# A change to a kernel

A Trainium2 kernel in Tile. Each change is traced through the code before it is run; then its result is given, and at the end why.

## The inputs

From the reference program:

~~~python
D_MODEL = 2048
BATCH = 1
SEQ = 256
DEPTH = 1
CHUNK = 64
D_BRANCH = D_MODEL // 2
HEAD_DIM = 64
RWKV_HEADS = D_BRANCH // HEAD_DIM
ATTN_HEADS = D_BRANCH // HEAD_DIM
LORA_DECAY = 64
LORA_ICLR = 64
DECAY_SCALE = 0.606531
PAST_CHUNKS = 8
PAST = PAST_CHUNKS * CHUNK
BAND = (PAST_CHUNKS + 1) * CHUNK
REL_CLIP = 256
N_BRANCH = 2
NORM_EPS = 1e-6
GN_EPS = 64e-5
IN_SIZES = (D_BRANCH,) * 8 + (D_MODEL,) * 2
D_IN = sum(IN_SIZES)
kernel_name = "hybrid_rwkv7_chunkattn_gated_block"
_first_inputs = setup_inputs
_narrow_inputs = setup_inputs
~~~

The reference program's inputs, by name, type and shape:

~~~text
x: float32 [1, 256, 2048]
pre_norm_g: float32 [1, 2048]
post_norm_g: float32 [1, 2048]
w_in: float32 [1, 2048, 12288]
mu_rkv: float32 [1, 3, 1024]
mu_wa: float32 [1, 2, 2048]
w0: float32 [1, 1024]
w1: float32 [1, 2048, 64]
w2: float32 [1, 64, 1024]
a0: float32 [1, 1024]
a1: float32 [1, 2048, 64]
a2: float32 [1, 64, 1024]
k_k: float32 [1, 1024]
k_a: float32 [1, 1024]
r_k: float32 [1, 16, 64]
ln_x_g: float32 [1, 1024]
ln_x_b: float32 [1, 1024]
rel_bias: float32 [1, 16, 513]
w_branch_rwkv: float32 [1, 1024, 2048]
w_branch_attn: float32 [1, 1024, 2048]
b_merge: float32 [1, 2, 2048]
w_out: float32 [1, 2048, 2048]
~~~

## The kernel

This version passes the check below. Parts that the changes do not touch are left out, as marked.

~~~python
from collections import deque
from contextlib import ExitStack
import concourse.bass as bass
import concourse.tile as tile
from concourse import mybir
from concourse.masks import make_identity
from concourse._compat import with_exitstack
F32 = mybir.dt.float32
F32R = mybir.dt.float32r
AF = mybir.ActivationFunctionType
ALU = mybir.AluOpType
AX = mybir.AxisListType
PSUM = bass.MemoryType.PSUM
DRAM = bass.MemoryType.DRAM
QF = 2
QB = 2
BQ = 2
BD = 1
NR = 3
NH = 4
NL = 4
ZI = 6
NWARM = 11
FIRST = ((0, 1), (1, 1), (2, 2))
ORDER = "q0 r2 v0 z0 v1 r6 r0 z2 q2 q4 q6 z4 r4 z6"
P = 128
D = 2048
DB = 1024
T = 256
C = 64
KT = D // P
KB = DB // P
DECAY = 0.606531
NORM_EPS = 1e-6
GN_EPS = 64e-5
V_PRE, V_MUW, V_MUA = 0, 16, 32
V_MUR, V_MUK, V_MUV = 48, 56, 64
V_A0, V_KK, V_KA, V_RK, V_LG, V_LB = 72, 80, 88, 96, 104, 112
NV = 120
H_A0, H_KA = 0, 8
O_R, O_K, O_V, O_ZR, O_Q, O_KA, O_VA, O_ZA, O_MR, O_MA = (
    0, 1024, 2048, 3072, 4096, 5120, 6144, 7168, 8192, 10240)
@with_exitstack
def kernel_body(ctx: ExitStack, tc, x, xt, vecs, w_in, wa1, w2, a2, w0, rel, w_br, w_ba, w_out, post_g, bm, out):
    nc = tc.nc
    PE, ACT, DVE, POOL = nc.tensor, nc.scalar, nc.vector, nc.gpsimd
    cp = ctx.enter_context(tc.tile_pool(name="cp", bufs=1))
    st = ctx.enter_context(tc.tile_pool(name="st", bufs=3))
    bg = ctx.enter_context(tc.tile_pool(name="bg", bufs=1))
    tp = ctx.enter_context(tc.tile_pool(name="tp", bufs=2))
    pm = ctx.enter_context(tc.tile_pool(name="pm", bufs=2, space=PSUM))
    ps = ctx.enter_context(tc.tile_pool(name="ps", bufs=4, space=PSUM))
    dr = ctx.enter_context(tc.tile_pool(name="dr", bufs=2, space=DRAM))
    def small(name):
        return ps.tile([P, 512], F32, tag="sm", name=name)
    def col(t, o):
        return t[:, o:o + 1]
    ahead = {}
    def queue(ins, go=True):
        e = ins.ins.engine
        if go and e in ahead:
            tc.add_manual_dep(ins.ins, ahead[e].name, mybir.DependencyInfo(
                mybir.DependencyClass.NoSync, mybir.DependencyReason.DATA), reason="queue")
        if go:
            ahead[e] = ins.ins
    def split(h, l, src, go=False):
        queue(ACT.activation(h, src, AF.Copy), go)
        queue(DVE.tensor_tensor(l, src, h.bitcast(F32), op=ALU.subtract), go)
    def w_tile(nm):
        return st.tile([P, 4, 256], F32, tag="raw", name=f"raw_{nm}", bufs=NR)
    def w_load(src, k0, c0, nm):
        t = w_tile(nm)
        nc.sync.dma_start(t, src[k0 * P:(k0 + 4) * P, c0:c0 + 256].rearrange("(k p) c -> p k c", p=P))
        return t
    def wide_chunks(src, c0, nm):
        def load(g):
            t = w_tile(f"{nm}{g}")
            nc.sync.dma_start(t.rearrange("p k c -> p (k c)").rearrange("p (k c) -> p k c", k=2),
                              src[g * 256:(g + 1) * 256, c0:c0 + 512].rearrange("(k p) c -> p k c", p=P))
            return t
        return [lambda g=g: load(g) for g in range(src.shape[0] // 256)]
    def chunks(src, ktiles, c0, nm):
        return [lambda g=g: w_load(src, g * 4, c0, f"{nm}{g}") for g in range(ktiles // 4)]
    vt = cp.tile([P, NV], F32, name="vt")
    nc.scalar.dma_start(vt, vecs)
    raw8 = bg.tile([P, 8, 4, 256], F32, tag="hth", name="raw8")
    hn = []
    hr = [bg.tile([P, n, 2, T], F32R, tag=t, name=f"hr_{t}") for t, n in (("A", 8), ("yrl", 4), ("yrh", 4))]
    xT = [bg.tile([P, 8, T], F32, tag=t, name=f"xT_{t}") for t in ("UV", "R")]
    xs2 = bg.tile([P, 4, T], F32, tag="bon", name="xs2")
    warm = cp.tile([P, 2], F32, name="warm")
    DVE.memset(warm, 1.0)
    ACT.activation(warm[:, 0:1], warm[:, 1:2], AF.Sqrt)
    wo = tp.tile([P, P], F32, tag="kk", name="wo")
# ... lines 95 to 98 left out
    def h_raw(k):
        t = hr[0][:, k] if k < 8 else hr[1 + (k - 8) // 4][:, k % 4]
        return t[:, 0, :], t[:, 1, :]
    def h_norm(k):
        return hn[0][:, k]
    def first_raw(g):
        def f(wh, wl):
            xg = xT[g // 2][:, (g % 2) * 4:(g % 2) * 4 + 4, :]
            raw = raw8[:, 2 * g]
            for k, n in FIRST if g == 0 else ((0, 4),):
                rows = slice((4 * g + k) * P, (4 * g + k + n) * P)
                queue(nc.sync.dma_start(xg[:, k:k + n, :], xt[rows, :].rearrange("(k p) t -> p k t", p=P)))
                queue((nc.sync if g else nc.scalar).dma_start(raw[:, k:k + n, :], w_in[rows, O_K:O_K + 256].rearrange("(k p) c -> p k c", p=P)))
            for k, n in FIRST if g == 0 else ((0, 4),):
                for i in range(k, k + n):
                    kk = 4 * g + i
                    hk = h_raw(kk)
                    queue(ACT.activation(hk[0], xg[:, i, :], AF.Copy, scale=col(vt, V_PRE + kk)), not g)
                    queue(DVE.scalar_tensor_tensor(hk[1], xg[:, i, :], col(vt, V_PRE + kk), hk[0].bitcast(F32),
                                                   op0=ALU.mult, op1=ALU.subtract), not g)
                split(wh[:, k:k + n, :], wl[:, k:k + n, :], raw[:, k:k + n, :], not g)
        f.whole = True
        return f
    def second_raw(g):
        def f(wh, wl):
            raw = raw8[:, 2 * g + 1]
            queue(nc.sync.dma_start(raw, w_in[g * 512:(g + 1) * 512, O_R:O_R + 256].rearrange("(k p) c -> p k c", p=P)))
            split(wh, wl, raw, not g)
            xg = xT[g // 2][:, (g % 2) * 4:(g % 2) * 4 + 4, :]
            if g == 0:
                queue(ACT.activation(xs2, xg, AF.Square))
            else:
                sq = bg.tile([P, 4, T], F32, tag=("v", "s", "v")[g - 1], name=f"xsq{g}")
                ACT.activation(sq, xg, AF.Square)
                DVE.tensor_tensor(xs2, xs2, sq, op=ALU.add)
        f.whole = True
        return f
    ident = cp.tile([P, P], F32, name="ident")
    make_identity(nc, ident)
    rones = tp.tile([P, 2, T], F32, tag="zs", name="rones", bufs=1)
    ones = rones[:, 1, 0:P]
    POOL.memset(ones, 1.0)
    onesb = cp.tile([P, P], F32, name="onesb")
# ... lines 142 to 144 left out
    onesr = cp.tile([P, P], F32R, name="onesr")
    DVE.tensor_copy(onesr, onesb)
    cen = cp.tile([P, P], F32, name="cen")
    DVE.scalar_tensor_tensor(cen, onesb, -1.0 / 64.0, ident, op0=ALU.mult, op1=ALU.add)
    eps = cp.tile([P, 3], F32, name="eps")
# ... lines 150 to 152 left out
    cum = cp.tile([P, 2, 65], F32, name="cum")
# ... lines 154 to 160 left out
    msk = cp.tile([P, 2, C], F32, name="msk")
    mtmp = tp.tile([P, 2, C], F32, tag="ta", name="mtmp")
# ... lines 163 to 166 left out
    m16 = cp.tile([P, C], F32, name="m16")
    POOL.memset(m16, 0.0)
    mt2 = tp.tile([P, C], F32, tag="ta", name="mt2")
# ... lines 170 to 175 left out
            POOL.affine_select(v, v, pattern=[[0, 16]], compare_op=ALU.is_ge, fill=0.0, base=o + b + 31, channel_multiplier=-1)
    DVE.tensor_copy(m16[64:128], mt2[64:128])
    om = cp.tile([P, 24], F32, name="om")
    DVE.tensor_scalar(om, vt[:, V_MUR:V_MUR + 24], -1.0, 1.0, op0=ALU.mult, op1=ALU.add)
    hv = cp.tile([P, 16], F32, name="hv")
    for o, v in ((H_A0, V_A0), (H_KA, V_KA)):
        DVE.tensor_scalar_mul(hv[:, o:o + 8], vt[:, v:v + 8], 0.5)
    side, back = deque(), deque()
    def step(d, n):
        while n > 0 and d:
            try:
                next(d[0])
                n -= 1
            except StopIteration:
                d.popleft()
    def pump(n):
        nonlocal turn
        turn += 1
        step(side, n)
        if turn % BD == 0:
            step(back, BQ)
    def drain():
        step(side, 10 ** 9)
        step(back, 10 ** 9)
    turn = 0
    plan = []
    def product(nm, raws, act, token_major, done=None, quota=1, before=None, wide=False, first=False):
        plan.append(dict(nm=nm, raws=raws, act=act, tm=token_major, done=done, quota=quota, before=before, wide=wide, first=first))
    def project(nm, c0, done, token_major=False, quota=1, **kw):
        product(nm, chunks(w_in, KT, c0, nm), kw.pop("act", h_norm), token_major, done, quota, **kw)
    def matmuls(acc, q, m, kk, k, wh, wl, first, last):
        a = q["act"](kk)
        ms = slice(m * P, (m + 1) * P)
        o = acc[:, m, 0:256]
        pair = not isinstance(a, tuple)
        if q["wide"]:
            wh, wl = (t.rearrange("p k c -> p (k c)").rearrange("p (k c) -> p k c", k=2) for t in (wh, wl))
# ... lines 213 to 218 left out
        else:
            ops = ((o, wh[:, k, ms], a[0]), (o, wh[:, k, ms], a[1]), (o, wl[:, k, ms], a[0]))
        for n, (d, u, v) in enumerate(ops):
            PE.matmul(d, u, v, start=first and n == 0, stop=last and n == len(ops) - 1)
    def run_plan():
        steps = [(q, g) for g in range(4) for q in plan[:2]] + [(q, g) for q in plan[2:] for g in range(len(q["raws"]))]
        parts = {}
        def prepare(n):
            q, g = steps[n]
            if q is plan[-1] and g == len(q["raws"]) - 1:
                wh = bg.tile([P, 4, 256], F32R, tag="v", name="wh_last")
                wl = bg.tile([P, 4, 256], F32R, tag="bon", name="wl_last")
            else:
                wh, wl = (st.tile([P, 4, 256], F32R, tag=t, name=f"{t}_{q['nm']}{g}", bufs=n) for t, n in (("wh", NH), ("wl", NL)))
# ... lines 233 to 235 left out
            else:
                split(wh, wl, raw())
            parts[n] = (wh, wl)
        ready = 0
        for n, (q, g) in enumerate(steps):
            while ready < len(steps) and ready <= n + 2:
                prepare(ready)
                ready += 1
            if g == 0:
                if q["before"]:
                    q["before"]()
                if q["first"]:
                    q["acc"] = small(f"acc_{q['nm']}").rearrange("p (m t) -> p m t", m=2)
                else:
                    q["acc"] = pm.tile([P, 2, 512], F32, tag="mm", name=f"acc_{q['nm']}")
            acc = q["acc"]
            ng = len(q["raws"])
            if q is plan[-1]:
                if g == ng - 1:
                    for m in range(2):
                        o = acc if not m else small("acc_last").unsqueeze(1).to_broadcast([P, 2, 512])
                        for kk in range(4 * ng):
                            matmuls(o, q, m, kk, kk % 4, *parts[n - ng + 1 + kk // 4], kk == 0, kk == 4 * ng - 1)
                        q["done"](o, m)
            elif q["wide"]:
                for m in range(2):
                    for k in range(2):
                        kk = 2 * g + k
                        matmuls(acc, q, m, kk, k, *parts[n], kk == 0, kk == 2 * ng - 1)
            else:
                if isinstance(q["act"](0), tuple) or q["tm"]:
                    cuts = [range(k, k + i) for k, i in FIRST] if n == 0 else (range(4),)
                else:
                    cuts = ()
                    wh, wl = parts[n]
                    for low in range(2):
                        for m in range(2):
                            for k in range(4):
                                a = q["act"](4 * g + k)
                                ms = slice(m * P, (m + 1) * P)
                                if low:
                                    PE.matmul(acc[:, m, 0:256], wl[:, k, ms], a[:, 0, :], start=False, stop=g == ng - 1 and k == 3)
                                else:
                                    PE.matmul(acc[:, m, :], wh[:, k, ms], a.rearrange("p n t -> p (n t)"), start=g == 0 and k == 0, stop=False)
                for ks in cuts:
                    for m in range(2):
                        for k in ks:
                            kk = 4 * g + k
                            one = q["first"]
                            matmuls(acc, q, m, kk, k, *parts[n], kk == 0 and (m == 0 or not one), kk == 4 * ng - 1 and (m == 1 or not one))
            if q is not plan[-1]:
                pump(q["quota"])
                if g == ng - 1 and q["done"]:
                    q["done"](acc)
    rbc = rones[:, 0, :]
    rb2 = rbc.unsqueeze(1).to_broadcast([P, 2, T])
    def norm_factor():
        DVE.tensor_tensor(xs2[:, 0:2, :], xs2[:, 0:2, :], xs2[:, 2:4, :], op=ALU.add)
        DVE.tensor_tensor(xs2[:, 0, :], xs2[:, 0, :], xs2[:, 1, :], op=ALU.add)
        pb = small("rb")
        PE.matmul(pb[:, :T], ones, xs2[:, 0, :], start=True, stop=True)
        ACT.activation(rbc, pb[:, :T], AF.Sqrt, scale=1.0 / D, bias=eps[:, 0:1])
        DVE.reciprocal(rbc, rbc)
    def normalise():
        hn.append(bg.tile([P, KT, 2, T], F32R, tag="hth", name="hn"))
        for g in range(4):
            xg = xT[g // 2][:, (g % 2) * 4:(g % 2) * 4 + 4, :]
            hg = hn[0][:, 4 * g:4 * g + 4]
            for i in range(4):
                DVE.scalar_tensor_tensor(xg[:, i, :], xg[:, i, :], col(vt, V_PRE + 4 * g + i), rbc, op0=ALU.mult, op1=ALU.mult)
            split(hg[:, :, 0, :], hg[:, :, 1, :], xg)
            yield
        RA.append(bg.tile([P, 2 * DB], F32, tag="R", name="RA"))
        nc.sync.dma_start(RA[0][64:128, DB:2 * DB], a2)
        POOL.memset(RA[0][0:64, DB:2 * DB], 0.0)
    def take(out, acc, raw=False):
        if raw:
            DVE.tensor_tensor(out, acc[:, :, 0:256], rb2, op=ALU.mult)
        else:
            ACT.activation(out, acc[:, :, 256:512], AF.Copy)
            DVE.tensor_tensor(out, acc[:, :, 0:256], out, op=ALU.add)
    w2e = bg.tile([65, DB], F32, tag="w2", name="w2e")
    RA = []
    zw = cp.tile([65, T], F32, name="zw")
    za = cp.tile([P, T], F32, name="za")
# ... lines 321 to 323 left out
    def lora_weights(q):
        if not q:
            ab = bg.tile([P, 8, 256], F32, tag="AB1", name="lab0")
            lab.extend((ab[:, 0:4], ab[:, 4:8]))
        else:
            lab.extend(bg.tile([P, 4, 256], F32, tag=t, name=f"lab_{t}") for t in ("Y", "s"))
        for g in (2 * q, 2 * q + 1):
            queue(nc.sync.dma_start(lab[g][:, :, 0:128], wa1[g * 512:(g + 1) * 512, :].rearrange("(k p) c -> p k c", p=P)))
    def lora_raw(g):
        def f(wh, wl):
            ab = lab[g]
            for n, o in ((0, V_MUW), (1, V_MUA)):
                mu = vt[:, o + 4 * g:o + 4 * g + 4].unsqueeze(2).to_broadcast([P, 4, 64])
                DVE.tensor_tensor(ab[:, :, 128 + 64 * n:192 + 64 * n], ab[:, :, 64 * n:64 * n + 64], mu, op=ALU.mult)
            split(wh, wl, ab)
        f.whole = True
        return f
    def lora_done(acc):
        sh = tp.tile([P, 2, T + 1], F32, tag="xs", name="lsh", bufs=2)
        POOL.memset(sh[:, :, 0:1], 0.0)
        take(sh[:, :, 1:T + 1], acc, True)
        t = tp.tile([P, T], F32, tag="ta", name="lz")
        DVE.tensor_tensor(t, sh[:, 0, 1:T + 1], sh[:, 1, 1:T + 1], op=ALU.subtract)
        DVE.tensor_tensor(t[0:64], t[0:64], sh[0:64, 1, 0:T], op=ALU.add)
        DVE.tensor_tensor(za[64:128], t[64:128], sh[64:128, 1, 0:T], op=ALU.add)
        ACT.activation(zw[0:64, :], t[0:64], AF.Tanh)
    yrt = []
    def yr(j):
        return yrt[0][:, j] if j < 4 else yrt[j // 2 - 1][:, j % 2]
    G = [None, None]
    HS = (slice(0, 64), slice(64, 128))
    SB = cp.tile([P, 4, 2, C], F32, name="SB")
    POOL.memset(SB, 0.0)
    def group_new(g):
        d = {}
        d["AB"] = [bg.tile([P, 2, 4, 4, C], F32, tag=(("AB0", "AB1"), ("yrl", "yrh"))[g][q], name=f"AB{g}{q}") for q in range(2)]
        d["v"] = bg.tile([P, 4, T], F32, tag="v", name=f"v{g}")
        d["bon"] = bg.tile([P, 4, T], F32, tag="bon", name=f"bon{g}")
        d["f"] = bg.tile([P, 4, 4], F32, tag="f", name=f"f{g}", bufs=2)
        d["s"] = bg.tile([P, 2, 512], F32, tag="s", name=f"s{g}")
        d["k"], d["r"] = {}, {}
        return d
    def group_decay(g):
        d = G[g]
        for i in range(2):
            p = small(f"lw{g}{i}")
            PE.matmul(p, zw[0:65, i * P:(i + 1) * P], w2e[0:65, g * 512:(g + 1) * 512], start=True, stop=True)
            ACT.activation(d["s"][:, i, :], p, AF.Tanh, scale=0.5)
            DVE.tensor_scalar(d["s"][:, i, :], d["s"][:, i, :], 0.5, 0.5, op0=ALU.mult, op1=ALU.add)
            yield
    def head_sums(sq, nm):
        hi, lo = (tp.tile([P, 2, T], F32R, tag="ta", name=f"{nm}{n}") for n in "hl")
        split(hi, lo, sq)
        p = small(nm)
        for n, t in enumerate((hi, lo)):
            PE.matmul(p, onesr, t.rearrange("p m t -> p (m t)"), start=n == 0, stop=n == 1)
        return p
    def duo_front(j0):
        g = j0 // 4
        d = G[g]
        q0 = j0 % 4
        qs = slice(q0, q0 + 2)
        k, r = d["k"][q0], d["r"][q0]
        if "A" not in d:
            d["A"] = bg.tile([P, 2, 4, 4, 2, C], F32, tag="A", name=f"A{g}")
            d["UV"] = bg.tile([P, 2, 4, 4, C], F32, tag="UV", name=f"UV{g}")
            for h in range(2):
                POOL.memset(d["UV"][HS[h], h], 0.0)
        AB, A, v, UV = d["AB"][q0 // 2], d["A"], d["v"], d["UV"]
        def ab(n, hs=slice(0, P)):
            return AB[hs, :, :, n, :].rearrange("p j c t -> p (j c) t")
        def ch(t, hs=slice(0, P)):
            return t[hs].rearrange("p j (c t) -> p (j c) t", c=4)
        sq = tp.tile([P, 2, T], F32, tag="kk", name=f"sq{j0}")
        for m in range(2):
            ACT.activation(sq[:, m, :], k[:, m, :], AF.Square, scale=col(vt, V_KK + j0 + m))
        pn = head_sums(sq, f"pn{j0}")
        rn = tp.tile([P, 2, T], F32, tag="rn", name=f"rn{j0}", bufs=1)
        ACT.activation(rn.rearrange("p m t -> p (m t)"), pn, AF.Sqrt)
        yield
        pp = tp.tile([P, 8, 65], F32, tag="pp", name=f"pp{j0}")
        iv = tp.tile([P, 8, C], F32, tag="iv", name=f"iv{j0}", bufs=1)
        ta = tp.tile([P, 2, T], F32, tag="ta", name=f"ta{j0}")
        for m in range(2):
            pc = small(f"pc{j0}{m}")
            for i in range(2):
                PE.matmul(pc[:, i * 130:(i + 1) * 130], d["s"][:, i, (q0 + m) * P:(q0 + m + 1) * P],
                          cum.rearrange("p c t -> p (c t)"), start=True, stop=True)
            pcv = pc[:, 0:260].rearrange("p (c t) -> p c t", c=4)
            ACT.activation(pp[:, 4 * m:4 * m + 4, :], pcv, AF.Exp, scale=-DECAY)
            ACT.activation(iv[:, 4 * m:4 * m + 4, :], pcv[:, :, 1:65], AF.Exp, scale=DECAY)
            pa = small(f"pa{j0}{m}")
            PE.matmul(pa[:, :T], RA[0][:, DB + (j0 + m) * P:DB + (j0 + m + 1) * P], za, start=True, stop=True)
            ACT.activation(ta[:, m, :], pa[:, :T], AF.Tanh, scale=0.5, bias=col(hv, H_A0 + j0 + m))
            yield
# ... lines 419 to 422 left out
        fr = tp.tile([P, 8], F32, tag="fr", name=f"fr{j0}")
        DVE.reciprocal(fr, pp[:, :, 0])
        frv = fr.rearrange("p (m c) -> p m c", m=2)
        ppv = pp.rearrange("p (m c) t -> p m c t", m=2)
        DVE.tensor_tensor(d["f"][:, qs, 0:3], frv[:, :, 1:4], ppv[:, :, 0:3, 64], op=ALU.mult)
        DVE.tensor_tensor(ab(1), ch(r), pp[:, :, 1:65], op=ALU.mult)
        yield
        kk = tp.tile([P, 2, T], F32, tag="kk", name=f"kk{j0}")
        for m in range(2):
            DVE.scalar_tensor_tensor(kk[:, m, :], k[:, m, :], col(vt, V_KK + j0 + m), rn[:, m, :], op0=ALU.mult, op1=ALU.mult)
        DVE.scalar_tensor_tensor(ab(0), ch(kk), -1.0, pp[:, :, 0:64], op0=ALU.mult, op1=ALU.mult)
        yield
        DVE.scalar_tensor_tensor(kk, ta, 1.0, kk, op0=ALU.add, op1=ALU.mult)
        for h in range(2):
            DVE.scalar_tensor_tensor(ab(2 + h, HS[h]), ch(kk, HS[h]), 0.5, iv[HS[h]], op0=ALU.mult, op1=ALU.mult)
        yield
        for m in range(2):
            DVE.tensor_scalar(ta[:, m, :], ta[:, m, :], 1.0, col(hv, H_KA + j0 + m), op0=ALU.subtract, op1=ALU.mult)
        DVE.scalar_tensor_tensor(k, ta, 1.0, k, op0=ALU.add, op1=ALU.mult)
        for h in range(2):
            DVE.tensor_tensor(ab(3 - h, HS[h]), ch(k, HS[h]), iv[HS[h]], op=ALU.mult)
        yield
        for m in range(2):
            DVE.scalar_tensor_tensor(r[:, m, :], r[:, m, :], col(vt, V_RK + j0 + m), k[:, m, :], op0=ALU.mult, op1=ALU.mult)
        pb = head_sums(r, f"pb{j0}")
        DVE.tensor_tensor(d["bon"][:, qs, :], pb.rearrange("p (m t) -> p m t", m=2), v[:, qs, :], op=ALU.mult)
        yield
        for m in range(2):
            jj = q0 + m
            pv = small(f"pv{j0}{m}")
            for c in range(4):
                for h in range(2):
                    PE.matmul(pv[HS[1 - h], c * C:(c + 1) * C], v[:, jj, c * C:(c + 1) * C], cen[:, HS[h]], start=True, stop=True)
            ACT.activation(UV[64:128, 0, jj].rearrange("p c v -> p (c v)"), pv[64:128, 0:256], AF.Copy)
            ACT.activation(UV[0:64, 1, jj].rearrange("p c v -> p (c v)"), pv[0:64, 0:256], AF.Copy)
            yield
            pA = [small(f"pA{j0}{m}{h}") for h in range(2)]
            for c in range(4):
                for h in range(2):
# ... lines 462 to 471 left out
    def group_back(g):
        d = G[g]
        AB, A, UV = d["AB"], d["A"], d["UV"]
        Au = A.rearrange("p h j c a t -> p h (j c) a t")
        nb = dr.tile([2, 4, 16, 16, 16], F32, tag="nb", name=f"nb{g}")
        rb = dr.tile([2, 4, 16, 16, 16], F32, tag="rb", name=f"rb{g}")
# ... lines 478 to 481 left out
        N = tp.tile([P, 16, 16], F32, tag="Z2", name=f"N{g}", bufs=3)
        nc.scalar.dma_start(N.rearrange("p i j -> p (i j)"), nb.rearrange("h b u i j -> (h b u) (i j)"))
        S = tp.tile([P, 16, 16], F32, tag="Z2", name=f"S{g}", bufs=3)
        pr = tp.tile([P, 256], F32, tag="kk", name=f"pr{g}")
        POOL.memset(S, 0.0)
        POOL.memset(S.rearrange("p i j -> p (i j)")[:, 0:256:17], 1.0)
        R = RA[0][:, 0:DB].rearrange("p (u t) -> p u t", u=16)
# ... lines 489 to 497 left out
                yield
        nc.scalar.dma_start(rb.rearrange("h b u i j -> (h b u) (i j)"), S.rearrange("p i j -> p (i j)"))
        for h in range(2):
            for b in range(4):
                p0 = 64 * h + 16 * b
                nc.scalar.dma_start(R[p0:p0 + 16, :, 16 * b:16 * b + 16], rb[h, b].rearrange("u i j -> i u j"))
        yield
        Rq = [R[:, q * 8:q * 8 + 8, :] for q in range(2)]
        A2, B2 = [slice(64 * h, 64 * h + 32) for h in range(2)], [slice(64 * h + 32, 64 * h + 64) for h in range(2)]
        p1, p2, p3, p4, Zt, Z2 = ([None, None] for _ in range(6))
        for q in range(2):
            Tj = tp.tile([P, 8, C], F32, tag="pp", name=f"T{g}{q}")
            DVE.transpose(Tj.rearrange("p u t -> p (u t)"), Rq[q].rearrange("p u t -> p (u t)"))
            p1[q] = small(f"z{g}{q}")
            for u in range(8):
                for h in range(2):
                    PE.matmul(p1[q][HS[h], u * C:(u + 1) * C], Au[HS[h], h, q * 8 + u, 0, :], Tj[HS[h], u, :], start=True, stop=True)
        yield
        for q in range(2):
            Zt[q] = tp.tile([P, 8, C], F32, tag="W", name=f"Z{g}{q}", bufs=2)
            DVE.tensor_tensor(Zt[q], p1[q].rearrange("p (u t) -> p u t", u=8), m16.unsqueeze(1).to_broadcast([P, 8, C]), op=ALU.mult)
            p2[q] = small(f"xx{g}{q}")
            for u in range(8):
                for h in range(2):
                    PE.matmul(p2[q][HS[h], u * C:(u + 1) * C], Zt[q][HS[h], u, :], Rq[q][HS[h], u, :], start=True, stop=True)
        yield
        for q in range(2):
            DVE.tensor_tensor(Rq[q], p2[q].rearrange("p (u t) -> p u t", u=8), Rq[q], op=ALU.add)
            T2 = tp.tile([P, 8, 32], F32, tag="Z2", name=f"T2{g}{q}", bufs=3)
            DVE.transpose(T2, Rq[q][:, :, 0:32])
            p3[q] = small(f"z2{g}{q}")
            for u in range(8):
                for h in range(2):
                    PE.matmul(p3[q][B2[h], u * 32:(u + 1) * 32], Au[A2[h], h, q * 8 + u, 0, 32:64], T2[A2[h], u, :], start=True, stop=True)
        yield
        for q in range(2):
            Z2 = tp.tile([P, 8, 32], F32, tag="Z2", name=f"Z2{g}{q}", bufs=3)
            ACT.activation(Z2[32:64].rearrange("p u t -> p (u t)"), p3[q][32:64, 0:256], AF.Copy)
            DVE.tensor_copy(Z2[96:128].rearrange("p u t -> p (u t)"), p3[q][96:128, 0:256])
            p4[q] = small(f"x2{g}{q}")
            for u in range(8):
                for h in range(2):
                    PE.matmul(p4[q][A2[h], u * 32:(u + 1) * 32], Z2[B2[h], u, :], Rq[q][B2[h], u, 32:64], start=True, stop=True)
        yield
        for q in range(2):
            ACT.activation(Rq[q][0:32, :, 32:64], p4[q][0:32, 0:256].rearrange("p (u t) -> p u t", u=8), AF.Copy)
            DVE.tensor_copy(Rq[q][64:96, :, 32:64], p4[q][64:96, 0:256].rearrange("p (u t) -> p u t", u=8))
        yield
        BTs = []
        for c in range(3):
            BTs.append(tp.tile([P, 4, P], F32, tag="BT", name=f"BT{g}{c}", bufs=3))
            pt = small(f"pt{g}{c}")
            for jj in range(4):
                PE.transpose(pt[:, jj * P:(jj + 1) * P], AB[jj // 2][:, jj % 2, c, 2:4, :].rearrange("p a t -> p (a t)"), ident)
            ACT.activation(BTs[c].rearrange("p j t -> p (j t)"), pt, AF.Copy)
        yield
        Y = bg.tile([P, 4, 4, C], F32, tag=("Y", "v")[g], name=f"Y{g}")
        d["Y"] = Y
        for c in range(4):
            pw = small(f"pw{g}{c}")
            for jj in range(4):
                for h in range(2):
                    PE.matmul(pw[HS[h], jj * C:(jj + 1) * C], A[:, h, jj, c, 0, :], UV[:, h, jj, c, :], start=jj == 0, stop=jj == 3 and not c)
            for jj in range(4):
                for h in range(2):
                    if c:
                        PE.matmul(pw[HS[h], jj * C:(jj + 1) * C], AB[jj // 2][:, jj % 2, c, 0, :], SB[:, jj, h, :], start=False, stop=jj == 3)
            W = tp.tile([P, 4, C], F32, tag="W", name=f"W{g}{c}", bufs=2)
            ACT.activation(W.rearrange("p j t -> p (j t)"), pw[:, 0:256], AF.Copy)
            pu = small(f"pu{g}{c}")
            for jj in range(4):
                for h in range(2):
                    PE.matmul(pu[HS[h], jj * C:(jj + 1) * C], R[HS[h], jj * 4 + c, :], W[HS[h], jj, :], start=True, stop=True)
            puv = pu[:, 0:256].rearrange("p (j t) -> p j t", j=4)
            DVE.tensor_copy(UV[HS[0], 0, :, c], puv[HS[0]])
            ACT.activation(UV[HS[1], 1, :, c], puv[HS[1]], AF.Copy)
            yield
            py = small(f"py{g}{c}")
            for jj in range(4):
                for h in range(2):
                    if c:
                        PE.matmul(py[HS[h], jj * C:(jj + 1) * C], SB[:, jj, h, :], AB[jj // 2][:, jj % 2, c, 1, :], start=jj == 0, stop=False)
            if c < 3:
                pg = small(f"pg{g}{c}")
                for jj in range(4):
                    for h in range(2):
                        PE.matmul(pg[HS[h], jj * C:(jj + 1) * C], BTs[c][:, jj, HS[h]], UV[:, h, jj, c, :], start=True, stop=True)
            for jj in range(4):
                for h in range(2):
                    PE.matmul(py[HS[h], jj * C:(jj + 1) * C], UV[:, h, jj, c, :], A[:, h, jj, c, 1, :], start=jj == 0 and not c, stop=jj == 3)
            if c < 3:
                pgv = pg[:, 0:256].rearrange("p (j t) -> p j t", j=4)
                for h in range(2):
                    fb = d["f"][HS[h], :, c].unsqueeze(2).to_broadcast([C, 4, C])
                    src = pgv[HS[h]]
                    sh = SB[HS[h], :, h, :]
                    if c:
                        DVE.tensor_tensor(sh, src, sh, op=ALU.add)
                        src = sh
                    DVE.tensor_tensor(sh, src, fb, op=ALU.mult)
            ACT.activation(Y[:, :, c, :], py[:, 0:256].rearrange("p (j t) -> p j t", j=4), AF.Copy)
            yield
        Yf = Y.rearrange("p j c t -> p j (c t)")
        for q in range(2):
            sq = tp.tile([P, 2, T], F32, tag="kk", name=f"ysq{g}{q}")
            ACT.activation(sq, Yf[:, 2 * q:2 * q + 2, :], AF.Square, scale=0.125)
            pvr = small(f"pvr{g}{q}")
            for m in range(2):
                PE.matmul(pvr[:, m * T:(m + 1) * T], onesb, sq[:, m, :], start=True, stop=True)
            rs = tp.tile([P, 2, T], F32, tag="pp", name=f"rs{g}{q}")
            ACT.activation(rs.rearrange("p m t -> p (m t)"), pvr, AF.Sqrt, bias=eps[:, 1:2])
            d[f"rs{q}"] = rs
        yield
        for q in range(2):
            for m in range(2):
                jj = 2 * q + m
                j = 4 * g + jj
                rs = d[f"rs{q}"][:, m, :]
                DVE.reciprocal(rs, rs)
                DVE.scalar_tensor_tensor(Yf[:, jj, :], Yf[:, jj, :], col(vt, V_LG + j), rs, op0=ALU.mult, op1=ALU.mult)
                yield
                DVE.scalar_tensor_tensor(Yf[:, jj, :], Yf[:, jj, :], col(vt, V_LB + j), d["bon"][:, jj, :], op0=ALU.add, op1=ALU.add)
                yield
        d["ready"] = True
    def rkv(j0, what):
# ... lines 623 to 625 left out
        def done(acc):
            nmk = "rkv"[what]
            xs = tp.tile([P, 2, T + 1], F32, tag="xs", name=f"xs{nmk}{j0}", bufs=2)
            POOL.memset(xs[:, :, 0:1], 0.0)
            take(xs[:, :, 1:T + 1], acc, j0 == 0 or (j0, what) == (2, 1))
            if what == 2:
                dst = d["v"][:, q0:q0 + 2, :]
            else:
                dst = tp.tile([P, 2, T], F32, tag=nmk, name=f"{nmk}{j0}")
                d[nmk][q0] = dst
            for m in range(2):
                j = j0 + m
                ACT.activation(dst[:, m, :], xs[:, m, 1:T + 1], AF.Copy, scale=col(om, 8 * what + j))
                DVE.scalar_tensor_tensor(dst[:, m, :], xs[:, m, 0:T], col(vt, V_MUR + 8 * what + j), dst[:, m, :], op0=ALU.mult, op1=ALU.add)
            if what == 2:
                side.append(duo_front(j0))
        return done
    kept = []
    def r0_done(acc):
        norm_factor()
        side.append(normalise())
        G[0] = group_new(0)
        nc.sync.dma_start(w2e[0:64, :], w2)
        nc.sync.dma_start(w2e[64:65, :], w0)
        rkv(0, 1)(kept[0])
        rkv(0, 0)(acc)
    product("k0", [first_raw(q) for q in range(4)], h_raw, False, kept.append, first=True)
    product("r0", [second_raw(q) for q in range(4)], h_raw, False, r0_done, first=True)
    def v0_raw(g):
        def f():
            t = w_tile(f"v0{g}")
            queue(nc.sync.dma_start(t, w_in[g * 512:(g + 1) * 512, O_V:O_V + 256].rearrange("(k p) c -> p k c", p=P)))
            if g in (1, 2):
                lora_weights(g - 1)
            return t
        return f
    product("v0", [v0_raw(g) for g in range(4)], h_raw, False, lambda acc: rkv(0, 2)(acc), quota=0)
    def lora_end(acc):
        lora_done(acc)
        side.insert(0, group_decay(0))
    product("lora", [lora_raw(q) for q in range(4)], h_raw, False, lora_end)
    def project_rkv(j0):
        def fresh():
            if j0 == 4:
                G[1] = group_new(1)
                side.append(group_decay(1))
        project(f"k{j0}", O_K + j0 * P, lambda acc: rkv(j0, 1)(acc), quota=QF, before=fresh, act=h_raw if j0 == 2 else h_norm)
        project(f"r{j0}", O_R + j0 * P, lambda acc: rkv(j0, 0)(acc), quota=QF)
        project(f"v{j0}", O_V + j0 * P, lambda acc: rkv(j0, 2)(acc), quota=QF)
    def z_gate(acc, nm, z):
        take(z, acc)
        th = tp.tile([P, 2, T], F32, tag="ta", name=f"th{nm}")
        ACT.activation(th, z, AF.Tanh, scale=0.5)
        DVE.scalar_tensor_tensor(z, th, 1.0, z, op0=ALU.add, op1=ALU.mult)
        return z
    def gate(j0, z):
        y = G[j0 // 4]["Y"].rearrange("p j c t -> p j (c t)")[:, j0 % 4:j0 % 4 + 2, :]
        DVE.scalar_tensor_tensor(z, y, 0.5, z, op0=ALU.mult, op1=ALU.mult)
        hl = yrt[0][:, j0:j0 + 2] if j0 < 4 else yrt[j0 // 2 - 1]
        split(hl[:, :, 0, :], hl[:, :, 1, :], z)
        yield
    def project_zr(j0):
        def done(acc):
            if not yrt:
                yrt.extend(bg.tile([P, n, 2, T], F32R, tag=t, name=f"yr_{t}") for t, n in (("AB1", 4), ("w2", 2), ("s", 2)))
            z = tp.tile([P, 2, T], F32, tag="iv" if j0 == ZI else "xs", name=f"zr{j0}", bufs=1 if j0 == ZI else 2)
            z_gate(acc, f"r{j0}", z)
            if "ready" in G[j0 // 4]:
                step([gate(j0, z)], 1)
            else:
                back.append(gate(j0, z))
        project(f"zr{j0}", O_ZR + j0 * P, done, quota=QB)
    va = []
    def project_va(n):
        def done(acc):
            ACT.activation(va[0][:, n * 512:(n + 1) * 512], acc[:, 0, :], AF.Copy)
            DVE.tensor_copy(va[1][:, n * 512:(n + 1) * 512], acc[:, 1, :])
        def first_va():
            t = bg.tile([P, 2, DB], F32, tag="AB0", name="va")
            va.extend((t[:, 0, :], t[:, 1, :]))
        product(f"va{n}", wide_chunks(w_in, O_VA + n * 512, f"va{n}"), h_norm, True, done, quota=QB, before=None if n else first_va, wide=True)
    ya = []
    def attend(j0, q, k, z):
        E = bg.tile([P, 4, T], F32, tag=("Y", "bon")[j0 // 2 % 2], name=f"E{j0}")
        nc.scalar.dma_start(E, bass.AP(rel.tensor, 2 * j0 * 513 + 129, [[1, P], [513, 4], [1, T]]))
        POOL.memset(E[0:64, :, 0:64], -1e30)
        yield
        spans = (slice(0, 128), slice(128, 384))
        mxs = []
        for m in range(2):
# ... lines 716 to 721 left out
            S = att[0][:, 2 * m:2 * m + 2, :]
            mx = tp.tile([P, 4, 3], F32, tag="mx", name=f"mx{j}")
            mxs.append(mx)
            for h in range(2):
                DVE.scalar_tensor_tensor(S[:, h, 0:128], pS[h][:, 0:128], 0.125, E[:, 2 * m + h, 0:128][:, ::-1], op0=ALU.mult, op1=ALU.add)
                DVE.scalar_tensor_tensor(S[:, h, 128:384], pS[h][:, 128:384], 0.125, E[:, 2 * m + h, :][:, ::-1], op0=ALU.mult, op1=ALU.add)
            for n, cs in enumerate(spans):
                DVE.tensor_reduce(mx[:, 2 * n:2 * n + 2, 0], S[:, :, cs], axis=AX.X, op=ALU.max, negate=True)
            yield
        for m in range(2):
            S, mx = att[0][:, 2 * m:2 * m + 2, :], mxs[m]
            for n, cs in enumerate(spans):
                for h in range(2):
                    ACT.activation(S[:, h, cs], S[:, h, cs], AF.Exp, bias=mx[:, 2 * n + h, 0:1], accum_out=mx[:, 2 * n + h, 1:2])
            DVE.reciprocal(mx[:, :, 2], mx[:, :, 1])
            for n, cs in enumerate(spans):
                for h in range(2):
                    DVE.tensor_scalar_mul(S[:, h, cs], S[:, h, cs], mx[:, 2 * n + h, 2:3])
            yield
        for m in range(2):
            S = att[0][:, 2 * m:2 * m + 2, :]
# ... lines 743 to 749 left out
        for m in range(2):
            for n, c0, c1 in ((0, 0, 256), (1, 256, 384)):
                for h in range(2):
                    vc = slice((2 * (j0 + m) + h) * C, (2 * (j0 + m) + h + 1) * C)
                    PE.matmul(po[m][HS[h], 128 * n:256], va[n][:, vc], att[1][:, 2 * m + h, c0:c1], start=not n, stop=bool(n))
        yield
        for m in range(2):
            j = j0 + m
            yg = tp.tile([P, T], F32, tag="rn", name=f"ya{j}", bufs=1)
# ... lines 759 to 761 left out
    tiles = {j0: {} for j0 in range(0, 8, 2)}
    def place(n):
        while not att:
            step(back, 1)
        return late[0][:, n]
    late = []
    def got(j0, **kw):
        t = tiles[j0]
        t.update(kw)
        if len(t) == 3:
            a = attend(j0, t["q"], t["k"], t["z"])
            (back if ya else later).append(a)
    def project_qk(j0):
        def done(what, tag):
            def f(acc):
                if j0 < 4:
                    t = tp.tile([P, 2, T], F32, tag=tag, name=f"a{what}{j0}")
                else:
                    t = place(j0 - 4 + (what == "k"))
                take(t, acc)
                got(j0, **{what: t})
            return f
        project(f"q{j0}", O_Q + j0 * P, done("q", "k"), quota=QB)
        project(f"ak{j0}", O_KA + j0 * P, done("k", "r"), quota=QB)
    def project_za(j0):
        def done(acc):
            if j0 < 4:
                z = tp.tile([P, 2, T], F32, tag="BT" if j0 else "zs", name=f"za{j0}", bufs=3 if j0 else 1)
            else:
                z = place(2 + j0 // 2)
            got(j0, z=z_gate(acc, f"a{j0}", z))
        project(f"za{j0}", O_ZA + j0 * P, done, quota=QB)
    later = []
    att = []
    def start_att():
        late.append(bg.tile([P, 6, 2, T], F32, tag="A", name="late"))
        att.extend(bg.tile([P, 4, 384], F32, tag=t, name=f"att_{t}") for t in ("yrl", "yrh"))
        ya.extend(bg.tile([P, 4, 2, T], F32R, tag=t, name=f"ya_{t}") for t in ("UV", "R"))
        back.extend(later)
        later.clear()
        yield
# ... lines 803 to 808 left out
    def start_merge():
        drain()
        mg.append(bg.tile([P, KT, T], F32R, tag="A", name="mgh"))
        mg.extend(bg.tile([P, KB, T], F32R, tag=t, name=f"mgl_{t}") for t in ("AB0", "yrl"))
    def turn_merged(c, t):
        for i in range(2):
            pm_t = small(f"tm{c}{i}")
            for u in range(2):
                for m in range(2):
                    PE.transpose(pm_t[:, u * T + m * P:u * T + (m + 1) * P], t[:, m, (2 * i + u) * P:(2 * i + u + 1) * P], ident)
            j = 4 * c + 2 * i
            split(mg[0][:, j:j + 2, :], mg[1 + j // 8][:, j % 8:j % 8 + 2, :], pm_t.rearrange("p (u t) -> p u t", u=2))
            yield
    for c in range(4):
        ts = {}
        def load_bias(w, c=c, ts=ts):
            def f():
                if not (c or w):
                    start_merge()
                bb = tp.tile([P, 512], F32, tag="bb", name=f"bb{w}{c}")
                ts["b"] = bb
                tc.keep_in_program_order(nc.sync.dma_start(bb, bm[w * D + c * 512:w * D + (c + 1) * 512].partition_broadcast(P)))
                if not w:
                    if c % 2:
                        ts[0], ts[1] = (bg.tile([P, 2, 512], F32, tag=t, name=f"g{c}_{t}") for t in ("Y", "bon"))
                    else:
                        g = bg.tile([P, 2, 2, 512], F32, tag="yrh", name=f"g{c}")
                        ts[0], ts[1] = g[:, 0], g[:, 1]
            return f
        def dm(w, c=c, ts=ts):
            def f(acc):
                t = ts[w]
                DVE.tensor_tensor(t, acc, ts["b"].unsqueeze(1).to_broadcast([P, 2, 512]), op=ALU.add)
                ACT.activation(t, t, AF.Tanh, scale=0.5)
            return f
        def du(w, c=c, ts=ts):
            def f(acc):
                DVE.scalar_tensor_tensor(ts[w], ts[w], 1.0, acc, op0=ALU.add, op1=ALU.mult)
                if w:
                    DVE.tensor_tensor(ts[0], ts[0], ts[1], op=ALU.add)
                    back.append(turn_merged(c, ts[0]))
            return f
        def wide(nm, src, k0, act, done, before=None):
            product(nm, wide_chunks(src, k0, nm), act, True, done, before=before, wide=True)
        wide(f"mr{c}", w_in, O_MR + c * 512, h_norm, dm(0), load_bias(0))
        wide(f"ma{c}", w_in, O_MA + c * 512, h_norm, dm(1), load_bias(1))
# ... lines 855 to 857 left out
    def start_out():
        fin["x"] = [bg.tile([P, D], F32, tag=t, name=f"xr_{t}") for t in ("yrh", "AB1")]
        fin["og"] = bg.tile([P, 2, D], F32, tag="hth", name="og")
        fin["gb"] = bg.tile([P, D], F32, tag="UV", name="gb")
        fin["so"] = cp.tile([P, 2, 5], F32, name="so")
        fin["sv"] = cp.tile([P, 2, 3], F32, name="sv")
        nc.scalar.dma_start(fin["gb"], post_g.partition_broadcast(P))
        for i in range(2):
            nc.scalar.dma_start(fin["x"][i], x[i * P:(i + 1) * P, :])
    def out_part(acc, cs, n, i):
        jk = tp.tile([P, 512], F32, tag="kk", name=f"jk{n}{i}")
        ACT.activation(jk[:, 0:cs.stop - cs.start], acc, AF.Square, accum_out=fin["so"][:, i, n:n + 1])
        DVE.tensor_tensor(fin["og"][:, i, cs], acc, fin["gb"][:, cs], op=ALU.mult)
    def out_last(acc, i):
        sv, og, xr, cs = fin["sv"][:, i, :], fin["og"], fin["x"][i], slice(1792, 2048)
        jk = tp.tile([P, 512], F32, tag="kk", name=f"jk4{i}")
# ... lines 874 to 877 left out
        cuts = [(0, 256), (256, 768), (768, 1280), (1280, 1792), (1792, 2048)]
        for n, (c0, c1) in enumerate(cuts):
            cs = slice(c0, c1)
            if n == 2 and i == 1:
                ACT.activation(og[:, i, cs], og[:, i, cs], AF.Copy, scale=sv[:, 2:3])
                POOL.tensor_tensor(xr[:, cs], og[:, i, cs], xr[:, cs], op=ALU.add)
            else:
                DVE.scalar_tensor_tensor(xr[:, cs], og[:, i, cs], sv[:, 2:3], xr[:, cs], op0=ALU.mult, op1=ALU.add)
        if i == 1:
            cuts[2:4] = cuts[3], cuts[2]
        for n, (c0, c1) in enumerate(cuts):
            (nc.sync, nc.scalar)[n % 2].dma_start(out[i * P:(i + 1) * P, c0:c1], xr[:, c0:c1])
    def wide_done(n):
        def f(acc):
            for i in range(2):
                out_part(acc[:, i, :], slice(n * 512, (n + 1) * 512), n, i)
        return f
    def out_done(acc):
        for i in range(2):
            out_part(acc[:, i, 0:256], slice(1536, 1792), 3, i)
            sv = fin["sv"][:, i, 0:1]
            DVE.tensor_reduce(sv, fin["so"][:, i, 0:4], axis=AX.X, op=ALU.add)
            DVE.tensor_scalar(sv, sv, 1.0 / D, eps[:, 2:3], op0=ALU.mult, op1=ALU.add)
    def mg_act(k):
        return mg[0][:, k, :], mg[1 + k // 8][:, k % 8, :]
    for n in range(3):
        product(f"o{n}", wide_chunks(w_out, n * 512, f"o{n}"), mg_act, True, wide_done(n), before=None if n else start_out, wide=True)
# ... lines 905 to 907 left out
def kernel(**inputs):
# ... lines 909 to 912 left out
    def cols(v):
        return v.reshape(-1, P).T
    mu = a["mu_rkv"][0]
    vecs = np.ascontiguousarray(np.concatenate([
# ... lines 917 to 928 left out
    for n, v in arrays.items():
        ins[n + "_d"] = v
        args.append(nc.dram_tensor(n + "_d", v.shape, F32, kind="ExternalInput").ap())
    out = nc.dram_tensor("out_d", (T, D), F32, kind="ExternalOutput").ap()
    with tile.TileContext(nc, schedule_with_timeline_sim=True) as tc:
        kernel_body(tc, *args, out)
    r = run_bass_kernel_spmd(nc, [ins], core_ids=[0])
    return r.results[0]["out_d"].reshape(1, T, D)
~~~

## The check

Each version is built for the chip and then run in the instruction-level simulator with its race detector on. The run must end, and the outputs must be finite and agree with the reference within bounds. A version can fail by a data race, a semaphore race, a deadlock, NaN or inf, wrong values, a read of memory that it has not written, or a refusal by the build. The simulator fills memory that was never written with NaN and refuses most reads of bytes that still belong to an earlier tile. Tile gives a tile its slot at its first write; tiles of one tag take their slots in the order in which the code first writes them, while other ready work may be reordered; a deadlock over slots is found when the kernel is built.

## Change 1, to the kernel above

~~~diff
--- before.py
+++ after.py
@@ -184,8 +184,7 @@
     def step(d, n):
         while n > 0 and d:
             try:
-                next(d[0])
-                n -= 1
+                n -= next(d[0]) or 1
             except StopIteration:
                 d.popleft()
     def pump(n):
@@ -365,17 +364,21 @@
         return d
     def group_decay(g):
         d = G[g]
+        if not g:
+            yield QF
         for i in range(2):
             p = small(f"lw{g}{i}")
             PE.matmul(p, zw[0:65, i * P:(i + 1) * P], w2e[0:65, g * 512:(g + 1) * 512], start=True, stop=True)
             ACT.activation(d["s"][:, i, :], p, AF.Tanh, scale=0.5)
             DVE.tensor_scalar(d["s"][:, i, :], d["s"][:, i, :], 0.5, 0.5, op0=ALU.mult, op1=ALU.add)
             yield
-    def head_sums(sq, nm):
+    def head_parts(sq, nm):
         hi, lo = (tp.tile([P, 2, T], F32R, tag="ta", name=f"{nm}{n}") for n in "hl")
         split(hi, lo, sq)
+        return hi, lo
+    def head_sums(parts, nm):
         p = small(nm)
-        for n, t in enumerate((hi, lo)):
+        for n, t in enumerate(parts):
             PE.matmul(p, onesr, t.rearrange("p m t -> p (m t)"), start=n == 0, stop=n == 1)
         return p
     def duo_front(j0):
@@ -397,7 +400,9 @@
         sq = tp.tile([P, 2, T], F32, tag="kk", name=f"sq{j0}")
         for m in range(2):
             ACT.activation(sq[:, m, :], k[:, m, :], AF.Square, scale=col(vt, V_KK + j0 + m))
-        pn = head_sums(sq, f"pn{j0}")
+        parts = head_parts(sq, f"pn{j0}")
+        yield
+        pn = head_sums(parts, f"pn{j0}")
         rn = tp.tile([P, 2, T], F32, tag="rn", name=f"rn{j0}", bufs=1)
         ACT.activation(rn.rearrange("p m t -> p (m t)"), pn, AF.Sqrt)
         yield
@@ -444,9 +449,13 @@
         yield
         for m in range(2):
             DVE.scalar_tensor_tensor(r[:, m, :], r[:, m, :], col(vt, V_RK + j0 + m), k[:, m, :], op0=ALU.mult, op1=ALU.mult)
-        pb = head_sums(r, f"pb{j0}")
+        parts = head_parts(r, f"pb{j0}")
+        yield
+        pb = head_sums(parts, f"pb{j0}")
         DVE.tensor_tensor(d["bon"][:, qs, :], pb.rearrange("p (m t) -> p m t", m=2), v[:, qs, :], op=ALU.mult)
         yield
+        while g and "solved" not in G[0]:
+            yield
         for m in range(2):
             jj = q0 + m
             pv = small(f"pv{j0}{m}")
@@ -506,13 +515,13 @@
         A2, B2 = [slice(64 * h, 64 * h + 32) for h in range(2)], [slice(64 * h + 32, 64 * h + 64) for h in range(2)]
         p1, p2, p3, p4, Zt, Z2 = ([None, None] for _ in range(6))
         for q in range(2):
-            Tj = tp.tile([P, 8, C], F32, tag="pp", name=f"T{g}{q}")
+            Tj = tp.tile([P, 8, C], F32, tag="xs", name=f"T{g}{q}", bufs=2)
             DVE.transpose(Tj.rearrange("p u t -> p (u t)"), Rq[q].rearrange("p u t -> p (u t)"))
             p1[q] = small(f"z{g}{q}")
             for u in range(8):
                 for h in range(2):
                     PE.matmul(p1[q][HS[h], u * C:(u + 1) * C], Au[HS[h], h, q * 8 + u, 0, :], Tj[HS[h], u, :], start=True, stop=True)
-        yield
+        yield BQ
         for q in range(2):
             Zt[q] = tp.tile([P, 8, C], F32, tag="W", name=f"Z{g}{q}", bufs=2)
             DVE.tensor_tensor(Zt[q], p1[q].rearrange("p (u t) -> p u t", u=8), m16.unsqueeze(1).to_broadcast([P, 8, C]), op=ALU.mult)
@@ -520,7 +529,7 @@
             for u in range(8):
                 for h in range(2):
                     PE.matmul(p2[q][HS[h], u * C:(u + 1) * C], Zt[q][HS[h], u, :], Rq[q][HS[h], u, :], start=True, stop=True)
-        yield
+        yield BQ
         for q in range(2):
             DVE.tensor_tensor(Rq[q], p2[q].rearrange("p (u t) -> p u t", u=8), Rq[q], op=ALU.add)
             T2 = tp.tile([P, 8, 32], F32, tag="Z2", name=f"T2{g}{q}", bufs=3)
@@ -529,7 +538,7 @@
             for u in range(8):
                 for h in range(2):
                     PE.matmul(p3[q][B2[h], u * 32:(u + 1) * 32], Au[A2[h], h, q * 8 + u, 0, 32:64], T2[A2[h], u, :], start=True, stop=True)
-        yield
+        yield BQ
         for q in range(2):
             Z2 = tp.tile([P, 8, 32], F32, tag="Z2", name=f"Z2{g}{q}", bufs=3)
             ACT.activation(Z2[32:64].rearrange("p u t -> p (u t)"), p3[q][32:64, 0:256], AF.Copy)
@@ -538,11 +547,11 @@
             for u in range(8):
                 for h in range(2):
                     PE.matmul(p4[q][A2[h], u * 32:(u + 1) * 32], Z2[B2[h], u, :], Rq[q][B2[h], u, 32:64], start=True, stop=True)
-        yield
+        yield BQ
         for q in range(2):
             ACT.activation(Rq[q][0:32, :, 32:64], p4[q][0:32, 0:256].rearrange("p (u t) -> p u t", u=8), AF.Copy)
             DVE.tensor_copy(Rq[q][64:96, :, 32:64], p4[q][64:96, 0:256].rearrange("p (u t) -> p u t", u=8))
-        yield
+        yield BQ
         BTs = []
         for c in range(3):
             BTs.append(tp.tile([P, 4, P], F32, tag="BT", name=f"BT{g}{c}", bufs=3))
@@ -550,7 +559,7 @@
             for jj in range(4):
                 PE.transpose(pt[:, jj * P:(jj + 1) * P], AB[jj // 2][:, jj % 2, c, 2:4, :].rearrange("p a t -> p (a t)"), ident)
             ACT.activation(BTs[c].rearrange("p j t -> p (j t)"), pt, AF.Copy)
-        yield
+        yield BQ
         Y = bg.tile([P, 4, 4, C], F32, tag=("Y", "v")[g], name=f"Y{g}")
         d["Y"] = Y
         for c in range(4):
@@ -564,6 +573,7 @@
                         PE.matmul(pw[HS[h], jj * C:(jj + 1) * C], AB[jj // 2][:, jj % 2, c, 0, :], SB[:, jj, h, :], start=False, stop=jj == 3)
             W = tp.tile([P, 4, C], F32, tag="W", name=f"W{g}{c}", bufs=2)
             ACT.activation(W.rearrange("p j t -> p (j t)"), pw[:, 0:256], AF.Copy)
+            yield BQ
             pu = small(f"pu{g}{c}")
             for jj in range(4):
                 for h in range(2):
@@ -571,7 +581,7 @@
             puv = pu[:, 0:256].rearrange("p (j t) -> p j t", j=4)
             DVE.tensor_copy(UV[HS[0], 0, :, c], puv[HS[0]])
             ACT.activation(UV[HS[1], 1, :, c], puv[HS[1]], AF.Copy)
-            yield
+            yield BQ
             py = small(f"py{g}{c}")
             for jj in range(4):
                 for h in range(2):
@@ -596,7 +606,8 @@
                         src = sh
                     DVE.tensor_tensor(sh, src, fb, op=ALU.mult)
             ACT.activation(Y[:, :, c, :], py[:, 0:256].rearrange("p (j t) -> p j t", j=4), AF.Copy)
-            yield
+            yield BQ
+        d["solved"] = True
         Yf = Y.rearrange("p j c t -> p j (c t)")
         for q in range(2):
             sq = tp.tile([P, 2, T], F32, tag="kk", name=f"ysq{g}{q}")
@@ -604,7 +615,7 @@
             pvr = small(f"pvr{g}{q}")
             for m in range(2):
                 PE.matmul(pvr[:, m * T:(m + 1) * T], onesb, sq[:, m, :], start=True, stop=True)
-            rs = tp.tile([P, 2, T], F32, tag="pp", name=f"rs{g}{q}")
+            rs = tp.tile([P, 2, T], F32, tag="xs", name=f"rs{g}{q}", bufs=2)
             ACT.activation(rs.rearrange("p m t -> p (m t)"), pvr, AF.Sqrt, bias=eps[:, 1:2])
             d[f"rs{q}"] = rs
         yield
@@ -701,7 +712,7 @@
             ACT.activation(va[0][:, n * 512:(n + 1) * 512], acc[:, 0, :], AF.Copy)
             DVE.tensor_copy(va[1][:, n * 512:(n + 1) * 512], acc[:, 1, :])
         def first_va():
-            t = bg.tile([P, 2, DB], F32, tag="AB0", name="va")
+            t = bg.tile([P, 2, DB], F32, tag="va", name="va")
             va.extend((t[:, 0, :], t[:, 1, :]))
         product(f"va{n}", wide_chunks(w_in, O_VA + n * 512, f"va{n}"), h_norm, True, done, quota=QB, before=None if n else first_va, wide=True)
     ya = []
@@ -825,7 +836,7 @@
             def f():
                 if not (c or w):
                     start_merge()
-                bb = tp.tile([P, 512], F32, tag="bb", name=f"bb{w}{c}")
+                bb = tp.tile([P, 512], F32, tag="xs", name=f"bb{w}{c}", bufs=2)
                 ts["b"] = bb
                 tc.keep_in_program_order(nc.sync.dma_start(bb, bm[w * D + c * 512:w * D + (c + 1) * 512].partition_broadcast(P)))
                 if not w:
~~~

### Trace

1. Hunks in order.
- `step`: the budget falls by the yielded value, or by 1.
- `group_decay`: for g=0, one leading `yield QF`.
- `head_sums`: split into `head_parts` (two "ta" tiles) and the matmuls (an "sm" PSUM tile).
- `duo_front`: a yield between these halves, twice; then a wait for `"solved" in G[0]` when g=1.
- `group_back`: `Tj` and `rs` move from tag "pp" to "xs"; many yields become `yield BQ`; a new yield sits between `W` and `pu`; `d["solved"]` is set after the chunk loop.
- `va`: tag "AB0" becomes "va".
- `bb`: tag "bb" becomes "xs".

2. `n -= next(d[0]) or 1`. Every plain `yield` gives None, hence 1. `yield BQ` gives 2, so with BQ=2 a pump runs one heavy stage. From `place`, `step(back, 1)` meeting a 2 leaves n=-1, and `while n > 0` ends. StopIteration still pops.

3. `group_decay(0)` goes to the head of `side` in `lora_end`. The four lora pumps (quota 1) have run the four yields of `normalise`. Counting pumps from k2 with quota 2: pump 1 is the leading yield, pump 2 the two decay stages, and pump 3 ends decay and `normalise` (which writes `RA`), then enters `duo_front(0)`. `RA` and `s` are therefore still written in code before the `pc` and `pa` matmuls read them.

4. Can the solved wait spin for ever? `pump` steps `side` and then `back` with bounded budgets, so a spinning `duo_front(4)` costs only its two steps while `back` advances. Only `drain` would spin 10**9 times, and that is first called in `start_merge`. An approximate schedule follows, taking rkv 2, 4 and 6 to come before ORDER (those lines are left out). v2 ends at pump 12. `duo_front(2)`, about 14 yields, ends near 20, and `group_back(0)` is presumably appended there. Its unseen triangular part shows one nested yield, perhaps 15 trips at two a pump, reaching about 28. Six heavy yields and then 4×3 follow, one a pump: solved at about 47 or 48. The merge lies far beyond.

5. Does the delay break group 1's consumers? `duo_front(4)` starts at about 25, reaches the wait near 29, resumes near 49 and ends near 50. `duo_front(6)` then runs to about 58. ORDER gives q0/ak0 to 44, r2 to 48, v0 to 56, z0 to 60, v1 to 68, r6 to 72. The zr6 tile uses tag "iv" with one buffer. `iv6` is written near pump 52, before zr6 at 72; the reverse order would have made a cycle. `gate(6)` joins `back` at 72, behind `group_back(1)` appended near 58, so `G[1]["Y"]` exists when it is read. The margin is more than ten pumps.

6. Tag "xs", two slots. `zr2` is written at about 48 and may hold a slot until `gate(2)`, which needs jj 2 and 3 of Y0. `rs00` and `rs01` then share the other slot. Is that a cycle? `rs00` is read only by the reciprocals and multiplies for jj 0 and 1, none of which needs `rs01`. These may run while the second Sqrt waits, and then `rs00` is released. The two tiles pass through one slot in turn. `Tj0` likewise frees after its own `p1` matmuls. In group 1, zr0 is gated directly because G[0] is ready, and zr6 is in "iv".

7. `bb` in "xs": 2048 bytes against 2056 for `xs`, with the same `bufs=2`. At `load_bias(0)` `start_merge` drains first, so the last `zr` gate is already in the code. The ordered DMA can wait for that gate, which needs no later weight load. Later biases alternate, each freed by its `dm` add.

8. "ta", two slots, across the new yield. Both halves are held until the matmul on `onesr`. A `th` written between would wait on that matmul, which does not depend on `th`. By the schedule, zr2 (48) falls in the solved wait after `pb`, and za0 (60) after `duo_front(6)`. `r` is not written again between `head_parts(r)` and the sums. The hi/lo pair still accumulates with start on n==0 into its own PSUM tile.

9. Tags with one buffer that cross groups. `bon1` is written in code near 29 while `bon0` is read near 53. The write can wait; its `pb` holds one of four "sm" slots, and three carry the stages: for example `Zt0` releases `p1[0]` before `p2[1]` needs a place. `UV1`'s memset likewise waits for UV0, and no UV0 access needs it. `A1` is first filled after the wait, when A0's last reads (`py`) are already in the code. `v1` is written at 24, after `duo_front(2)`.

10. `va`: [P,2,1024] fp32 adds 8192 bytes, and "bb" frees 4096. Visible bytes per partition: cp 8256; st 45056; bg 127104 (hth 32768, A 16384, six of 8192 for yrl, yrh, UV, R, AB0 and AB1, five of 4096 for bon, v, s, Y and w2, f 128, va 8192); tp 44352. The total is 224768, against 220672 before. The Trainium skill's SBUF page gives 229376 active and about 212992 after the descriptor scratch. The earlier version passes above the second figure, so the scratch cannot bind in full here. Visible headroom to the active size is 4608. Left-out lines may hold small tiles, so the sum is close but fits as printed. `va` is written whole by va0 and va1 before `attend` reads it, and "AB0" is now free for `mgl`.

11. The new yield after `W` leaves `W` (two slots) written and `pu` still reading it. UV and SB updates keep their code order within the generator. `rs` keeps shape [P,2,T], written whole before the reciprocal. Operands and engines are unchanged throughout.

12. Partly left out: `attend`, `duo_front`, `group_back`, `prepare`, `run_plan` and the ORDER loop; the exact pump numbers rest on that. The riskiest new access is `rs` in "xs" beside a held `zr2`, closed by `DVE.reciprocal(rs, rs)` and its multiplies depending on one q only. Space is the second risk, then a slot cycle. No fault was established, so a pass is expected.

Verdict before the run: it passes the check (chance of passing: 80 in 100).

### Result

The version passed the check.

## Why change 1 passed

A near version deadlocked:

~~~text
DeadlockException: Deadlock detected!
Tile UV1_1799 (needed by I-1800, InstMemset from kernel.py::394) is waiting for a slot of tag 'UV' of pool 'bg' (bufs=1); all of that tag's slots are held by UV0_886.
Tile bon1_1238 (needed by I-2099, InstTensorTensor from kernel.py::455) is waiting for a slot of tag 'bon' of pool 'bg' (bufs=1); all of that tag's slots are held by bon0_476.
Tile pg00_2157 (needed by I-2158, InstMatmult from kernel.py::592) is waiting for a slot of tag 'sm' of pool 'ps' (bufs=4); all of that tag's slots are held by pA400_2144, pA401_2145, pb4_2096, pv40_2133.
[cut]
~~~

From that version to this one:

~~~diff
--- before.py
+++ after.py
@@ -455,4 +455,6 @@
         DVE.tensor_tensor(d["bon"][:, qs, :], pb.rearrange("p (m t) -> p m t", m=2), v[:, qs, :], op=ALU.mult)
         yield
+        while g and "solved" not in G[0]:
+            yield
         for m in range(2):
             jj = q0 + m
@@ -606,4 +608,5 @@
             ACT.activation(Y[:, :, c, :], py[:, 0:256].rearrange("p (j t) -> p j t", j=4), AF.Copy)
             yield BQ
+        d["solved"] = True
         Yf = Y.rearrange("p j c t -> p j (c t)")
         for q in range(2):
~~~

The place most likely to break was the four-slot PSUM tag "sm". The near version's message names its four holders: `pb4`, `pv40`, `pA400` and `pA401`. `pg00` waits for a slot.

`pb4` can only be read by I-2099, which waits for `bon1`, and `bon0` holds that slot until group 0's final adds. `pv40` is evacuated into `UV1`, whose memset waits for `UV0`. `UV0` still has group 0's `pg` and `py` matmuls ahead, and those need "sm" slots. `pA400` and `pA401` are likely copied into `A1`, which would wait for `A0`; those lines are left out and the message is cut.

`while g and "solved" not in G[0]:` stands before `pv = small(...)`, and `d["solved"] = True` stands after the chunk loop. So every `pw`, `pu`, `py` and `pg` of group 0 is first written before group 1's `pv` and `pA`. While group 0 solves, only `pb4` is stuck, and three slots circulate. Afterwards `UV0` and `A0` have their last solve reads already written, so `UV1` and `A1` can follow, and `pvr` can get a slot.

The deciding rule comes from the check's text: a tag's tiles take slots at first write, in code order. The message shows three of the waits, and the printed code joins them into the cycle. It arose in the build, so no program reached a chip.

The trace in hindsight. The forecast was right. Step 9 decided it: `pb` holds one of four "sm" slots "and three carry the stages", with `A1` filled after the wait. It did not say that the wait also keeps `pv40` and both `pA4` tiles out of "sm". Its remark that no `UV0` access needs `UV1` holds only thanks to that wait; without it `pv40` closes the loop. Step 4 treated the wait only as a possible endless spin.

One estimate in steps 4 and 5 is false. In the near version `pg00_2157` comes directly after the stage of `pA401_2145`, so group 0 is already in chunk 0 when `duo_front(4)` reaches the place of the wait. About nine heavy stages remain, so the wait lasts about ten pumps, not the twenty from 29 to 49, and step 8's placing of zr2 (48) inside it is doubtful. The margins only grow, so the verdict stands. The byte sum recounts to 224768, leaving 4608. Steps 4, 5, 6 and 8 rested on estimated pump numbers and left-out lines. The pass settles the doubts about space, the spin and the slot cycles for the build and simulator.

To carry over. When two interleaved generators share a small PSUM tag, count the slots held by tiles whose evacuation waits on a single-buffer tag still owned by the other generator, and check that a code-order gate leaves that owner enough slots to finish.
